# A change to a kernel

A Trainium2 kernel in raw Bass. Each change is traced through the code before it is run; then its result is given, and at the end why.

## The inputs

From the reference program:

~~~python
D_MODEL = 1024
BATCH = 1
SEQ = 512
DEPTH = 1
N_META = 16
RWKV_HEAD_DIM = 64
RWKV_HEADS = D_MODEL // RWKV_HEAD_DIM
RWKV_WIDTH = RWKV_HEADS * RWKV_HEAD_DIM
DECAY_LORA = 64
AAA_LORA = 64
GATE_LORA = 160
RWKV_LN_EPS = 64e-5
DIFF_HEAD_DIM = 64
DIFF_HEADS = D_MODEL // (2 * DIFF_HEAD_DIM)
DIFF_V_DIM = 2 * DIFF_HEAD_DIM
DIFF_QK_WIDTH = 2 * DIFF_HEADS * DIFF_HEAD_DIM
DIFF_V_WIDTH = DIFF_HEADS * DIFF_V_DIM
ROPE_THETA = 500000.0
ROPE_DIM = DIFF_HEAD_DIM // 4
D_FF = 4 * D_MODEL
N_BRANCH = 2
Q_BLOCK = 128
NORM_EPS = 1e-5
SUBLN_EPS = 1e-5
RWKV_COLS = 3 * RWKV_WIDTH + DECAY_LORA + AAA_LORA + GATE_LORA
DIFF_COLS = 2 * DIFF_QK_WIDTH + DIFF_V_WIDTH
GATE_COLS = N_BRANCH * D_MODEL
N_IN = RWKV_COLS + DIFF_COLS + GATE_COLS
_first_inputs = first_inputs
_narrow_inputs = first_inputs
CHUNK = 64
GDN_HEADS = 4
GDN_DK = 128
GDN_DV = 128
CONV_W = 4
GLA_HEADS = 4
GLA_DK = 64
GLA_DV = 128
GLA_RANK = 16
GLA_NORMALIZER = 16.0
HGRN_HEADS = 4
HGRN_EXPAND = 128
def setup_inputs(seed=0):
    out = dict(first_inputs(seed))
    for name, value in second_inputs(seed + 1).items():
        if name != "x":
            out[name + "_2"] = value
    for name, value in third_inputs(seed + 2).items():
        if name != "x":
            out[name + "_3"] = value
    return out
def setup_inputs(seed=0):
    import zlib
    import numpy as np
    out = dict(_drawn_inputs(seed))
    spreads = {}
    factors = {'gdn_dt_bias_2': 5.397,
     'norm_gain_3': 8.0,
     'b_forget_3': 8.0,
     'fox_qk_gain_3': 8.0,
     'moba_qk_gain_3': 8.0,
     'swa_qk_gain_3': 8.0,
     'sinks_3': 64.0,
     'rel_bias_3': 8.0}
    for name, (base, spread) in spreads.items():
        noise = np.random.default_rng([zlib.crc32(name.encode()), seed]).standard_normal(out[name].shape)
        drawn = base * np.exp(spread * noise) if base else spread * noise
        out[name] = __import__('jax').numpy.asarray(drawn.astype(out[name].dtype))
    for name, factor in factors.items():
        out[name] = (out[name] * factor).astype(out[name].dtype)
    return out
~~~

## The kernel

This version passes the check below. Parts that the changes do not touch are left out, as marked.

~~~python
import math
import numpy as np
import concourse.bass as bass
from concourse import mybir
F32 = mybir.dt.float32
F32R = mybir.dt.float32r
BF16 = mybir.dt.bfloat16
ALU = mybir.AluOpType
ACT = mybir.ActivationFunctionType
AXX = mybir.AxisListType.X
MUL, ADD, SUB, MAX, MIN = ALU.mult, ALU.add, ALU.subtract, ALU.max, ALU.min
RING = 5
U32 = mybir.dt.uint32
SLAB = 1024
T1, T2, META = 528, 512, 16
CH, NCH = 88, 6
# ... lines 17 to 20 left out
def constants():
# ... lines 22 to 30 left out
    for l in LEVELS:
        same = (i[:, None] // (2 * l)) == (i[None, :] // (2 * l))
        up = same & (i[:, None] % (2 * l) < l) & (i[None, :] % (2 * l) >= l)
# ... lines 34 to 41 left out
    pos = np.arange(T1, dtype=np.float32)
# ... lines 43 to 64 left out
    bk = np.where(d < 16, d, large)
# ... lines 66 to 70 left out
    off, out = 0, {}
# ... lines 72 to 77 left out
    P = {}
    def vec(name, a):
        a = np.asarray(a, np.float32).reshape(-1)
        P[name] = a.reshape(-1, 128).T
# ... lines 82 to 85 left out
        P[name] = z
    def rep(name, a):
        P[name] = np.broadcast_to(np.asarray(a, np.float32).reshape(1, -1), (128, np.asarray(a).size))
# ... lines 89 to 129 left out
def pack_weights(I):
    A = lambda n: np.asarray(I[n], np.float32).reshape(np.asarray(I[n]).shape[-2:]) if np.asarray(I[n]).ndim == 3 else np.asarray(I[n], np.float32)
# ... lines 132 to 150 left out
    at = {}
    off = 0
    for n, s in zip("aq ak av be dt ag bq bk bv lr bg cq cf ci cg ma mb mc".split(),
                    (512, 512, 512, 4, 4, 512, 256, 256, 512, 16, 512, 512, 512, 512, 512, 1024, 1024, 1024)):
        at[n] = w[:, off:off + s]
# ... lines 156 to 173 left out
    for group in range(4):
        experts = range(4 * group, 4 * group + 4)
# ... lines 176 to 181 left out
    at, off = {}, 0
    for n, s in zip("fq fk fv ff fg mq mk mv mg sq sk sv sg wq wk wv wg".split(),
                    (256, 256, 256, 4, 256, 256, 256, 256, 256, 256, 256, 256, 256, 256, 128, 128, 256)):
        at[n] = w[:, off:off + s]
# ... lines 186 to 203 left out
def slots():
# ... lines 205 to 218 left out
class Book:
    def __init__(self, nc, known):
        self.nc, self.known, self.now, self.sems, self.count = nc, known, {}, {}, {}
# ... lines 222 to 225 left out
    def up(self, sem, event, by=1):
        self.count[sem] = self.count.get(sem, 0) + by
        self.now[event] = (sem, self.count[sem])
        return self.sem(sem), by
    def at(self, *event):
        sem, n = self.known[event] if self.known else ("con", 1)
        return self.sem(sem), n
    def put(self, key, value):
        self.now[key] = value
    def get(self, key, default):
        return self.known[key] if self.known else default
class Engine:
    def __init__(self, nc, eng, book, step):
        self.nc, self.eng, self.book, self.step, self.seen, self.work = nc, eng, book, step, {}, []
        self.beside, self.place, self.owed, self.alone = iter(()), None, None, False
    def wait_ge(self, sem, n):
        if self.seen.get(sem.num, 0) < n:
            self.settle()
            self.seen[sem.num] = n
            self.eng.wait_ge(sem, n)
    def own(self, ins, event):
        sem = self.of(event)
        ins.then_inc(*self.book.up(sem, event))
        self.last = self.owed = (sem, self.book.count[sem])
# ... lines 250 to 257 left out
    def ready(self):
        self.settle()
        self.alone = False
        return self.eng
# ... lines 262 to 278 left out
        for _ in range(beside):
            next(self.beside, None)
        for _ in range(work):
# ... lines 282 to 311 left out
        self.own(self.ready().activation(out, a, f, bias=bias, scale=scale, accum_out=accum), event)
# ... lines 313 to 315 left out
    def copy(self, out, a, *event, scale=1.0):
        self.own(self.ready().activation(out, a, ACT.Copy, scale=scale), event)
class Vector(Engine):
    def tt(self, out, a, b, op, *event):
        self.own(self.ready().tensor_tensor(out, a, b, op), event)
    def ts(self, out, a, s1, s2, op0, op1, *event):
        if op1 is None:
            self.own(self.ready().tensor_scalar(out, a, s1, None, op0), event)
        else:
            self.own(self.ready().tensor_scalar(out, a, s1, s2, op0, op1), event)
    def stt(self, out, a, s, b, op0, op1, *event):
        self.own(self.ready().scalar_tensor_tensor(out=out, in0=a, scalar=s, in1=b, op0=op0, op1=op1), event)
    def cp(self, out, a, *event):
        self.own(self.ready().tensor_copy(out, a), event)
# ... lines 330 to 334 left out
        self.own(self.ready().tensor_reduce(out, a, AXX, op, negate=neg), event)
# ... lines 336 to 341 left out
class Tensor(Engine):
    def __init__(self, nc, eng, book, ps, ring, ident):
        super().__init__(nc, eng, book, "pe")
        self.ps, self.ring, self.ident = ps, ring, ident
        self.free, self.nbank, self.kept, self.slabs = [None] * 8, 0, set(), []
    def bank(self, n, *emptied):
# ... lines 348 to 351 left out
        for i in range(b, b + n):
            if self.free[i]:
                self.wait_ge(*self.book.at(*self.free[i]))
# ... lines 355 to 361 left out
    def slab(self, off, *done, size=SLAB):
# ... lines 363 to 366 left out
    def mm(self, out, l, r, start=True, stop=True, skip=False):
        self.last_ins = self.eng.matmul(out, l, r, start=start, stop=stop, skip_group_check=skip)
# ... lines 369 to 371 left out
    def did(self, *event):
        sem = self.of(event)
        self.last_ins.then_inc(*self.book.up(sem, event))
        self.last = (sem, self.book.count[sem])
    def also(self, *event):
        self.book.put(event, self.last)
    def colsum(self, event, emptied, ones, srcs, T, of=()):
# ... lines 379 to 391 left out
def view(ps, b, n, T, m0=0, m1=128):
# ... lines 393 to 397 left out
class Memory:
    def __init__(self, nc, arena, ring, at):
        self.nc, self.arena, self.top, self.at, self.made = nc, arena, 0, at, {}
        self.limit = arena.shape[1]
        self.ring = ring
# ... lines 403 to 407 left out
    def rounded(self, ap, width):
        name, c0, n = ap.tensor.name, ap.offset, ap.shape[1]
        out = []
        for c in range(c0, c0 + n, width):
            if (name, c, width) not in self.made:
                self.made[name, c, width] = self.nc.alloc_sbuf_tensor_at(
                    f"{name}_{c}_{width}", [128, width], F32R, offset=self.at[name] + 4 * c)
            out.append(self.made[name, c, width])
        return out
# ... lines 417 to 421 left out
        return self.nc.alloc_sbuf_tensor_at(f"{name}_{c}_whole", [128, n], U32, offset=self.at[name] + 4 * c)
class Run:
    def __init__(self, K, name, offs, hi, behind=None):
        self.name, self.offs, self.behind = name, offs, behind
        self.highs, self.lows, self.after, self.then = 0, 0, [], None
# ... lines 427 to 438 stand in the diff
        return
    n, raw, low = raw_of(K, run, i)
    A.wait_ge(*landed(K, n))
    if i >= len(run.hi):
        A.wait_ge(*K.book.at("slab", run.name, i - len(run.hi)))
    elif run.behind:
        A.wait_ge(*K.book.at(*run.behind[i]))
    A.copy(run.hi[i % len(run.hi)][:, 0:run.offs[i][1]], raw, "hi", run.name, i)
def dve_lo(K, run, i):
    V = K.V
    if i >= len(run.offs):
        return
    n, raw, low = raw_of(K, run, i)
    V.wait_ge(*K.book.at("hi", run.name, i))
    V.tt(low, raw, run.hi[i % len(run.hi)][:, 0:run.offs[i][1]], SUB, "lo", run.name, i)
HALF = SLAB // 2
def pe_half(K, run, off):
    P, i = K.P, len(run.offs)
    run.offs.append((off, HALF))
    n, raw = P.slab(off, "slab", run.name, i, size=HALF)
    P.wait_ge(*K.book.at("lo", run.name, i))
    lo, hi = K.halves[n % RING]
    return (lambda k: hi[:, 128 * k:128 * k + 128]), (lambda k: lo[:, 128 * k:128 * k + 128]), ("slab", run.name, i)
def pool_half(K, run):
    G, i = K.G, run.lows
    run.lows += 1
    n, raw, _ = raw_of(K, run, i)
    lo, hi = K.halves[n % RING]
# ... lines 467 to 496 left out
def pe_weights(K, run, i):
    P = K.P
    off, size = run.offs[i]
    n, raw = P.slab(off, "slab", run.name, i, size=size)
    P.wait_ge(*K.book.at("lo", run.name, i))
    hi = run.hi[i % len(run.hi)]
    return (lambda k: hi[:, 128 * k:128 * k + 128]), (lambda k: K.ring_r[n % RING][:, 128 * k:128 * k + 128])
def pe_two3(K, first, second, xh, xl, of):
    P, T, todo = K.P, xh[0].shape[1], []
    for wh, wl, emptied, m in (first, second):
# ... lines 507 to 509 left out
        for n, (wh, wl, out, m) in enumerate(todo):
# ... lines 511 to 514 left out
    P, T = K.P, src.shape[1]
    P.wait_ge(*K.book.at(*of))
    P.mm(K.ps[:, 512 * b:512 * b + T], K.c["ones"], src, k == 0, k == 7)
def pe_lin3(K, run, i, emptied, xh, xl, of=(), nk=8, x0=0):
    P, T = K.P, xh[0].shape[1]
    n = 2 if T > 512 else 1
    wh, wl = pe_weights(K, run, i)
# ... lines 522 to 528 left out
def pe_lin(K, off, done, emptied, x, T, m=128, of=()):
    P = K.P
# ... lines 531 to 540 left out
def out_of(K, n, T, *emptied, m0=0, m1=128):
    return view(K.ps, K.book.get(("bank",) + emptied, 0), n, T, m0, m1)
def bank_of(K, *emptied):
    return K.book.get(("bank",) + emptied, 0)
def act_squares(K, name, x, sq, T, of=()):
    A = K.A
# ... lines 547 to 550 left out
def pe_sum8(K, name, sq, T, of=None):
# ... lines 552 to 554 left out
    A, n = K.A, 2 if T > 512 else 1
# ... lines 556 to 558 left out
def dve_rms(K, name, x, wcol, out, T, rs, o0=0):
    V = K.V
# ... lines 561 to 563 left out
def pe_lnorm(K, name, x, sq, T, of=()):
    P = K.P
    P.colsum(("mean", name), ("centred", name, 7), K.c["ones"], [x[:, k * T:(k + 1) * T] for k in range(8)], T, of)
    pe_sum8(K, name, sq, T)
def dve_centre(K, name, x, T):
    V, n = K.V, 1
    V.wait_ge(*K.book.at("mean", name))
    for k in range(8):
        xs = x[:, k * T:(k + 1) * T]
# ... lines 573 to 577 left out
def dve_lnorm_parts(K, name, x, g, b_, hi, lo, T, rs):
    V = K.V
    dve_centre(K, name, x, T)
    V.wait_ge(*K.book.at("root", name))
    for k in range(8):
        xs = x[:, k * T:(k + 1) * T]
# ... lines 584 to 586 left out
def dve_lnorm(K, name, x, g, b_, out, T, rs):
    V = K.V
    dve_centre(K, name, x, T)
    V.wait_ge(*K.book.at("root", name))
    for k in range(8):
        xs = x[:, k * T:(k + 1) * T]
        V.stt(xs, xs, g[:, k:k + 1], rs, MUL, MUL)
        V.ts(out[:, k * T:(k + 1) * T], xs, b_[:, k:k + 1], None, ADD, None, "normed", name, k)
def run_of(off, n, size=SLAB):
    return [(off + i * size, size) for i in range(n)]
def memory1(K):
    M, T, m = K.mem, T1, Bag()
# ... lines 599 to 604 left out
    late, M.limit = M.limit, M.arena.shape[1]
    M.top = m.mark
# ... lines 607 to 612 left out
    m.at, m.bt = m.pads[0][:, 0:T], m.pads[1][:, 0:T]
    m.sets = []
    for _ in range(2):
# ... lines 616 to 623 left out
    d.q, d.k, d.t1, d.t2, d.V, d.O = M(T), M(T), M(T), M(T), M(5 * 128), M(T)
    d.P = [M(T) for _ in range(4)]
# ... lines 626 to 630 left out
    for _ in range(2):
# ... lines 632 to 639 left out
    M.limit = late
    M.top = m.mark
    m.hx_r, m.lx_r = [[q[:, META:T] for q in x] for x in (m.hh_r, m.h_r)]
    T = T2
    m.orw, m.od, m.oyh, m.oy, m.odh = [M(8 * T) for _ in range(5)]
    M.top = (max(M.top, unit) + 7) // 8 * 8
    m.sg = [M(T) for _ in range(6)]
    wh = [M(1024) for _ in range(3)]
# ... lines 648 to 651 left out
    M.top = m.mark + 8 * T
# ... lines 653 to 656 left out
    up, down = run_of(91 * SLAB, 32), run_of(123 * SLAB, 32)
    wh = wh[1:3] + wh[0:1]
# ... lines 659 to 662 left out
    M.top = m.base + 8 * 512
# ... lines 664 to 674 left out
def blk(K, b, ci, rows=slice(0, CH), w=CH):
    o = 512 * (b + ci // 3) + (ci % 3) * w
    return K.ps[rows, o:o + w]
def part(K, b, ci, k, n, w=32):
    return K.ps[k:k + n, 512 * b + w * ci:512 * b + w * ci + w]
def pe_rwkv(K, m):
    P, at, ps, p, c, T = K.P, K.book.at, K.ps, K.p, K.c, T1
# ... lines 682 to 745 left out
    for hp in range(8):
# ... lines 747 to 769 left out
        for nme, l, r in (("Ak", m.kt, m.at), ("Mb", m.bt, d.rt), ("Mk", m.kt, d.rt)):
            b2 = [P.bank(2, "rw_masked", nme, hp, hh) for hh in range(2)]
            for ci in range(NCH):
                S = slice(CH * ci, CH * ci + CH)
# ... lines 774 to 862 left out
        by = P.bank(2, "rw_y", hp)
        P.keep(by, 2)
        P.wait_ge(*at("rw_wt", hp))
        for ci in range(NCH):
            S = slice(CH * ci, CH * ci + CH)
# ... lines 868 to 906 left out
    P.place = None
# ... lines 908 to 924 left out
    for _ in P.beside:
# ... lines 926 to 930 left out
    A, at, ps, p, T = K.A, K.book.at, K.ps, K.p, T1
# ... lines 932 to 965 left out
        A.act(m.e, m.cum, ACT.Exp, scale=EH)
# ... lines 967 to 1001 left out
        for _ in range(7):
# ... lines 1003 to 1050 left out
    A.place = None
# ... lines 1052 to 1057 left out
    for _ in A.beside:
# ... lines 1059 to 1063 left out
    V, at, ps, p, c, T = K.V, K.book.at, K.ps, K.p, K.c, T1
# ... lines 1065 to 1147 left out
        for _ in range(4):
# ... lines 1149 to 1227 left out
    V.place = None
    for _ in range(8):
        V.advance_both()
    V.drain()
    for _ in V.beside:
# ... lines 1233 to 1241 left out
    P, at, ps, c, T, d = K.P, K.book.at, K.ps, K.c, T1, m.df
# ... lines 1243 to 1333 left out
def act_diff(K, m):
    A, at, ps, c, T, d = K.A, K.book.at, K.ps, K.c, T1, m.df
# ... lines 1336 to 1346 left out
    def values(hd, i):
# ... lines 1348 to 1352 left out
        last = ("df_wt", hd, i)
# ... lines 1354 to 1371 left out
        for _ in range(3):
# ... lines 1373 to 1396 left out
    V, at, ps, c, p, T, d, lam = K.V, K.book.at, K.ps, K.c, K.p, T1, m.df, m.lam
# ... lines 1398 to 1438 left out
        for _ in range(3 + 2):
# ... lines 1440 to 1450 left out
def pool_heads(K, m, oy, od):
    G, at, T = K.G, K.book.at, T1
    for taken, what, i in m.wr.after:
        while m.wr.lows < min(taken + 3, len(m.wr.offs)):
            pool_half(K, m.wr)
        S = slice(T2 * i, T2 * i + T2)
        if what == "od":
            G.wait_ge(*at("df_od", i))
            G.ready().dma_start(od[:, S], m.df.t1[:, META:T]).then_inc(*K.book.up("od_kept", ("od_kept", i), by=16))
        else:
            G.wait_ge(*at("rw_out", i))
            G.ready().dma_start(oy[:, S], m.fin[0][:, META:T]).then_inc(*K.book.up("oy_kept", ("oy_kept", i), by=16))
    while m.wr.lows < len(m.wr.offs):
        pool_half(K, m.wr)
    G.wait_ge(*at("end", "pe", "heads"))
    G.wait_ge(*at("end", "act", "heads"))
    G.wait_ge(*at("end", "dve", "heads"))
    G.wait_ge(*at("oy_kept", 7))
    for n in range(2):
        S = slice(4 * n * T2, 4 * n * T2 + 4 * T2)
        G.ready().dma_start(m.oy[:, S], oy[:, S]).then_inc(*K.book.up("oy_in%d" % n, ("oy_in", n), by=16))
    G.wait_ge(*at("od_kept", 7))
    G.ready().dma_start(m.od, od).then_inc(*K.book.up("od_in", ("od_in",), by=16))
# ... lines 1474 to 1490 left out
def act_gates(K, m):
    A, at, T = K.A, K.book.at, T2
    act_first(K, m.wg)
    A.wait_ge(*at("end", "pe", "heads"))
    A.wait_ge(*at("end", "dve", "heads"))
    for k in range(8):
        act_next(K, m.wg, k)
        A.wait_ge(*at("slab", "gates", k))
# ... lines 1499 to 1513 left out
def act_widened(K, m, k):
    A, xs, T = K.A, m.orw[:, k * T2:k * T2 + T2], T2
# ... lines 1516 to 1518 left out
def dve_gates(K, m):
    V, at, T = K.V, K.book.at, T2
    V.wait_ge(*at("end", "pe", "heads"))
    V.wait_ge(*at("end", "act", "heads"))
# ... lines 1523 to 1535 left out
    for k in range(8):
        S = slice(k * T, k * T + T)
# ... lines 1538 to 1544 left out
        V.wait_ge(*at("slab", "gates", branch_slab(k)))
# ... lines 1546 to 1549 left out
    for k in range(8):
        xs = m.orw[:, k * T:k * T + T]
# ... lines 1552 to 1557 left out
        V.wait_ge(*at("slab", "gates", 26 + k))
# ... lines 1559 to 1562 left out
    V = K.V
    V.wait_ge(*K.book.at("h2_hi", k))
    V.stt(m.lx_r[k], m.orw[:, k * T2:k * T2 + T2], K.p["nmlp"][:, k:k + 1], m.hx_r[k], MUL, SUB, "h2_low", k)
def pool_gates(K, m):
    G, at, T = K.G, K.book.at, T2
    for k in range(8):
        S = slice(k * T, k * T + T)
# ... lines 1570 to 1578 left out
def pe_mlp(K, m):
    P, at, T = K.P, K.book.at, T2
    i = 0
    for half in range(2):
# ... lines 1583 to 1587 left out
        for k in range(8):
# ... lines 1589 to 1598 left out
            if half:
                for kk in (k - 1,) if k < 7 else (6, 7):
# ... lines 1601 to 1604 left out
                    if kk >= 0:
                        S = slice(kk * T2, kk * T2 + T2)
# ... lines 1607 to 1613 left out
def act_mlp(K, m):
    A, at, T = K.A, K.book.at, T2
    i = 0
    for half in range(2):
        for k in range(16):
            S = slice(k * T, k * T + T)
# ... lines 1620 to 1636 left out
def act_squared(K, m, half, k):
    A, S = K.A, slice(k * T2, k * T2 + T2)
    A.wait_ge(*K.book.at("relu", half, k))
    if half and k == 0:
        A.wait_ge(*K.book.at("slab", "mlp", 31))
    A.act(m.Hl[:, S], m.rl[k % 2], ACT.Square, "H_sq", half, k)
    A.copy(m.Hh_r[k][:], m.Hl[:, S], "H_hi", half, k)
def act_finished(K, m, k):
    A, xs = K.A, m.orw[:, k * T2:k * T2 + T2]
# ... lines 1646 to 1648 left out
def dve_mlp(K, m):
    V, at, T, p = K.V, K.book.at, T2, K.p
    i = 0
    for half in range(2):
        for k in range(16):
# ... lines 1654 to 1658 left out
            V.wait_ge(*at("slab", "mlp", i))
# ... lines 1660 to 1663 left out
        for k in range(8):
            xs = m.orw[:, k * T:k * T + T]
# ... lines 1666 to 1670 left out
            V.wait_ge(*at("slab", "mlp", i - 1))
            V.tt(xs, xs, out_of(K, 1, T, "h3", half, k), ADD, "h3", half, k)
    V.stage_end("dve", "block1")
def dve_hidden(K, m, half, k):
    V, S = K.V, slice(k * T2, k * T2 + T2)
# ... lines 1676 to 1689 left out
def dve_block1(K, m):
    V, T = K.V, T1
    V.wait_ge(*K.book.at("root", "mix"))
    for k in range(9):
        if k < 8:
            S = slice(k * T, k * T + T)
# ... lines 1696 to 1706 left out
def memory2(K, x):
    M, T, m = K.mem, T2, Bag()
    m.x, m.start = x, M.top
    m.h, m.O, m.rs = M(8 * T), M(12 * T), M(T)
    mark = M.top
    m.LR = M(T)
    m.G = {n: M(16) for n in ("be", "nbe", "v", "sp", "g", "cu", "to", "ec", "el", "eks", "bec", "ea", "s", "s2")}
# ... lines 1714 to 1716 left out
    U.q, U.k, U.v, U.g, U.er, U.D, U.DT, U.A, U.AT, U.XT = [M(T) for _ in range(10)]
    U.M, U.VB, U.KB, U.KS, U.qi, U.u, U.wT, U.n0, U.n1 = [M(T) for _ in range(9)]
# ... lines 1719 to 1726 left out
    m.V, m.Gt, m.acc = [M(T) for _ in range(2)], [M(T) for _ in range(2)], [M(T) for _ in range(2)]
    m.Sg, m.el = [M(128) for _ in range(2)], M(8)
    m.L = {n: M(4) for n in ("m", "e", "r", "lb", "om", "llb", "l1")}
    M.top = (M.top + 7) // 8 * 8
    m.spare, m.sg = M.top, m.rs
    m.hh = [M(T) for _ in range(6)] + [K.c["rst88"][:, 0:T], K.c["oh"]]
    m.hh_r = [M.rounded(q, T)[0] for q in m.hh]
    wh = [K.p[n] for n in ("w2a2", "g2a", "g2b")] + [K.c["cossin"][:, 0:1024]]
    m.wx = Run(K, "mixers", [], wh)
    w0 = N1 * SLAB
    M.top = mark
    m.Oh, m.bg = M(12 * T), M(24 * T)
    assert M.top <= m.spare
    m.h_r, m.O_r, m.Oh_r, m.y_r = [M.rounded(q, T) for q in (m.h, m.O, m.Oh, x)]
    m.wb = Run(K, "branches", [(w0 + 46 * SLAB + k * (SLAB + 512), 512) for k in range(24)] + run_of(w0 + 81 * SLAB, 8),
# ... lines 1742 to 1756 stand in the diff
    m.st = M(64)
# ... lines 1758 to 1764 stand in the diff
def bc4(ap):
    return ap.unsqueeze(1).to_broadcast([128, 4, 128])
def v4(ap):
    return ap.rearrange("p (j t) -> p j t", j=4)
# ... lines 1769 to 1790 left out
        for _ in s:
            pass
ORDER = "ddddddddlddldldddllldllddldlldldllddldldgldgdldglgldglglddglgldlldldlddldldlddlldldlddldlddllddlddlllldllgddlglddgldgldgldgdglddgllddllllldldddlldllldddldlddldllddlglldgdldlgdgdldglgdlggldldldllddddldldldlddldllldllldldgldgldgldlgdgdldgdgldgllddlddldllddlddldlldldddllllldgldddgldglddlgdlgldgdldgldldgllddldldlddldddlldllddddldddlllgllllglllglglgdldddgglldgdldddddlddllldddddddddd"
def pe_mixers(K, m):
    P, at, ps, c, p, T, U, W = K.P, K.book.at, K.ps, K.c, K.p, T2, m.U, m.W
    w0 = N1 * SLAB
    s16 = c["sel16"].rearrange("p (e j) -> p e j", e=16)
    def bk(b):
        return ps[:, 512 * b:512 * b + 512]
# ... lines 1800 to 1835 left out
        wh, wl, over = pe_half(K, m.wx, w0 + half * HALF)
# ... lines 1837 to 1852 left out
        P.last_ins = P.eng.transpose(bk(b)[:, 24:32], m.LR[32:40, J4[3]], c["ident"][32:40, 32:40])
# ... lines 1854 to 2040 left out
        off = w0 + 17 * SLAB
# ... lines 2042 to 2077 left out
def act_mixers(K, m, bg):
    A, at, ps, c, p, T, U, W, G = K.A, K.book.at, K.ps, K.c, K.p, T2, m.U, m.W, m.G
    def bk(*emptied):
        b = bank_of(K, *emptied)
        return ps[:, 512 * b:512 * b + 512]
# ... lines 2083 to 2102 left out
    def gate_out():
        if made:
# ... lines 2105 to 2109 left out
            A.ready().dma_start(bg[:, i * T:i * T + T], m.sg).then_inc(*K.book.up("b_kept", ("b_kept", i), by=16))
# ... lines 2111 to 2243 left out
        A.act(x, x, ACT.Exp, scale=-1.0)
# ... lines 2245 to 2308 left out
def dve_mixers(K, m):
    V, at, ps, c, p, T, U, W, G = K.V, K.book.at, K.ps, K.c, K.p, T2, m.U, m.W, m.G
    def bk(*emptied):
        b = bank_of(K, *emptied)
        return ps[:, 512 * b:512 * b + 512]
# ... lines 2314 to 2320 left out
    ready = set()
# ... lines 2322 to 2561 left out
def pool_mixers(K, m):
    G, at, W = K.G, K.book.at, m.W
# ... lines 2564 to 2567 left out
    G.wait_ge(*at("end", "dve", "block1"))
# ... lines 2569 to 2597 left out
def act_branches(K, m):
    A, at, T = K.A, K.book.at, T2
    act_first(K, m.wb)
    A.tables(ACT.Sigmoid)
    A.wait_ge(*at("end", "pe", "mixers"))
    A.wait_ge(*at("end", "dve", "mixers"))
    A.wait_ge(*at("end", "pool", "mixers"))
# ... lines 2605 to 2613 left out
def dve_branches(K, m):
    V, at, T = K.V, K.book.at, T2
    dve_first(K, m.wb)
    split_dve(V, m.Oh_r[11][:], m.O[:, 11 * T:12 * T], m.O_r[11][:], "b_Osplit", 11)
    V.wait_ge(*at("end", "pe", "mixers"))
    V.wait_ge(*at("end", "act", "mixers"))
    V.wait_ge(*at("end", "pool", "mixers"))
# ... lines 2621 to 2623 left out
    for k in range(8):
        ys = m.x[:, k * T:k * T + T]
        for br in range(3):
            dve_next(K, m.wb, i)
            V.wait_ge(*at("b_sigma", i))
            V.wait_ge(*at("slab", "branches", i))
# ... lines 2630 to 2642 left out
    for k in range(8):
# ... lines 2644 to 2649 left out
        V.wait_ge(*at("slab", "branches", 24 + k))
# ... lines 2651 to 2653 left out
def pool_branches(K, m, bg):
    G, at, T = K.G, K.book.at, T2
    G.wait_ge(*at("end", "pe", "mixers"))
    G.wait_ge(*at("end", "act", "mixers"))
    G.wait_ge(*at("end", "dve", "mixers"))
    G.wait_ge(*at("b_kept", 23))
    for n in range(4):
        k0, k1 = GATE_PART.index(n), 8 - GATE_PART[::-1].index(n)
        S = slice(3 * k0 * T, 3 * k1 * T)
        G.ready().dma_start(m.bg[:, S], bg[:, S]).then_inc(*K.book.up("b_gates%d" % n, ("b_gates", n), by=16))
# ... lines 2664 to 2666 left out
BLOCKS, PAIRS, EQ = 7, 4, ALU.is_equal
def pe_experts(K, m):
    P, at, ps, c, T = K.P, K.book.at, K.ps, K.c, T2
    def bk(b):
        return ps[:, 512 * b:512 * b + 512]
# ... lines 2672 to 2700 left out
                    yield
    def placed(g):
        P.wait_ge(*at("e_hot", g))
        P.wait_ge(*at("x_tl", 1, 3))
        for k in range(8):
# ... lines 2706 to 2724 stand in the diff
            i = 24 * b + 4 * e + q
# ... lines 2726 to 2732 stand in the diff
    def turn(b, e):
        P.wait_ge(*at("e_gated", b, e))
        o, x = P.bank(1, "e_H", b, e), m.esg[e]
        for f in range(2):
            P.tr(bk(o)[:, 128 * f:128 * f + 128], x[:, 128 * f:128 * f + 128])
        P.did("e_turn", b, e)
    def down(b):
# ... lines 2740 to 2742 left out
        for kk in range(8):
            i = 24 * b + 16 + kk
            wh, wl = weights(i)
            e, S = kk // 2, slice(128 * (kk % 2), 128 * (kk % 2) + 128)
            P.wait_ge(*at("e_H", b, e))
            for n in range(2):
                C = slice(512 * n, 512 * n + 512)
                P.mm3([bk(out[n])], m.Hh_r[e][:, S], m.Hl_r[e][:, S], wh[:, C], wl[:, C], kk == 0, kk == 7)
            P.did("slab", "experts", i)
# ... lines 2752 to 2756 left out
    for n, _ in enumerate(turned()):
# ... lines 2758 to 2762 left out
    for b in range(BLOCKS):
# ... lines 2764 to 2769 left out
        if b % 2 and b // 2 + 1 < PAIRS:
# ... lines 2771 to 2780 left out
    P.stage_end("pe", "experts")
def act_experts(K, m, yd):
    A, at, T = K.A, K.book.at, T2
# ... lines 2784 to 2787 left out
    A.wait_ge(*at("end", "pe", "branches"))
    A.wait_ge(*at("end", "dve", "branches"))
# ... lines 2790 to 2793 left out
        for j in range(4):
            for n, x in (("h", m.xt_r), ("l", m.xl_r)):
                A.wait_ge(*at("x_tr" + n, half, j))
                A.copy(x[j][:, 512 * half:512 * half + 512], out_of(K, 1, T, "x_t" + n, half, j), "x_t" + n, half, j)
# ... lines 2798 to 2804 stand in the diff
    placed(0, range(8))
    for b in range(BLOCKS):
        i = 24 * b
        for e in range(4):
            for q in range(4):
                act_next(K, m.we, i)
                i += 1
            A.wait_ge(*at("slab", "experts", i - 1))
# ... lines 2813 to 2815 left out
        if b % 2 and b // 2 + 1 < PAIRS:
            placed(b // 2 + 1, range(0, 8, 2))
        for kk in range(8):
            act_next(K, m.we, i)
# ... lines 2820 to 2822 left out
        A.wait_ge(*at("slab", "experts", i - 1))
        if b > 1:
            A.wait_ge(*at("e_st", b - 2))
        A.copy(m.ysb[b % 2][:, 0:512], out_of(K, 1, T, "e_y", b, 0), "e_y", b, 0)
        A.wait_ge(*at("e_y", b, 1))
        A.ready().dma_start(yd[128 * b:128 * b + 128, :], m.ysb[b % 2]).then_inc(*K.book.up("yst%d" % (b % 2), ("e_st", b), by=16))
# ... lines 2829 to 2836 left out
    A.stage_end("act", "experts")
def dve_experts(K, m):
    V, at, T, R, p = K.V, K.book.at, T2, m.R, K.p
    dve_first(K, m.we)
    V.wait_ge(*at("root", "ln1"))
    for k in range(9):
        if k < 8:
            S = slice(k * T, k * T + T)
            V.stt(m.x[:, S], m.h[:, S], p["ln1_g"][:, k:k + 1], m.rs, MUL, MUL, "ln1_g", k)
        if k:
            V.wait_ge(*at("e_xhi", k - 1))
            V.stt(m.x_r[k - 1][:], m.x[:, (k - 1) * T:k * T], p["ln1_b"][:, k - 1:k], m.xh_r[k - 1][:], ADD, SUB, "e_xlow", k - 1)
    V.wait_ge(*at("end", "pe", "branches"))
    V.wait_ge(*at("end", "act", "branches"))
# ... lines 2851 to 2857 stand in the diff
    def turned(b, e):
        V.wait_ge(*at("e_Hhi", b, e))
        V.tt(m.Hl_r[e][:], out_of(K, 1, 256, "e_H", b, e), m.Hh_r[e][:], SUB, "e_H", b, e)
    dve_group(K, m)
# ... lines 2862 to 2868 stand in the diff
            for q in range(4):
                dve_next(K, m.we, i)
                i += 1
# ... lines 2872 to 2877 stand in the diff
            if b == BLOCKS - 1:
                S = slice(1024 * e, 1024 * e + 1024)
                V.tt(m.h[:, S], m.xl_r[e][:], m.xt_r[e][:], ADD)
        if b % 2 and b // 2 + 1 < PAIRS:
# ... lines 2882 to 2890 stand in the diff
            if kk == 2:
                turned(b, 3)
        if b == BLOCKS - 1:
            dve_no_tables(K, m.third)
        V.wait_ge(*at("slab", "experts", i - 1))
        if b > 1:
            V.wait_ge(*at("e_st", b - 2))
        V.cp(m.ysb[b % 2][:, 512:1024], out_of(K, 1, T, "e_y", b, 1), "e_y", b, 1)
    dve_tables(K, m.third)
    for j in range(4):
        V.wait_ge(*at("e_got", j))
        V.stt(m.yt[j], m.h[:, 1024 * j:1024 * j + 1024], ALPHA, m.yt[j], MUL, ADD)
        for h in range(2):
            V.own(V.ready().bn_stats(m.st[:, 6 * h:6 * h + 6], m.yt[j][:, 512 * h:512 * h + 512]), ())
        s = m.st[:, 16 + 4 * j:20 + 4 * j]
        V.own(V.ready().bn_aggr(s[:, 0:2], m.st[:, 0:12]), ())
        V.ts(s[:, 2:3], s[:, 0:1], -1.0, None, MUL, None, "e_bn", j)
    V.stage_end("dve", "experts")
def dve_group(K, m):
    V, at, R, p = K.V, K.book.at, m.R, K.p
    V.wait_ge(*at("r_turn"))
    V.cp(R["sc"], out_of(K, 1, 64, "r_got"), "r_got")
# ... lines 2913 to 2915 left out
    first = True
    for a in range(4):
        for b_ in range(a + 1, 4):
            V.tt(gs if first else tmp, sel[a], sel[b_], ADD)
            if not first:
                V.tt(gs, gs, tmp, MAX)
            first = False
# ... lines 2923 to 2932 left out
def dve_slots(K, m, pos):
    V, at, R, p = K.V, K.book.at, m.R, K.p
# ... lines 2935 to 2938 left out
    for j in range(1, 4):
        before, here, all_ = cu[:, 12 + 4 * j:16 + 4 * j], cu[:, 4 * j:4 * j + 4], cu[:, 16 + 4 * j:20 + 4 * j]
# ... lines 2941 to 2957 left out
def dve_shares(K, m):
    V, at, R, p = K.V, K.book.at, m.R, K.p
    cu, pos, row = R["cnt"][:, 0:32], R["cnt"][:, 48:52], R["cnt"][:, 52:55]
    upto, which = R["gs"][:, 21:24], R["gs"][:, 32:44]
    for j in range(3):
        V.ts(which[:, 4 * j:4 * j + 3], upto, j + 0.5, None, ALU.is_lt, None)
        V.red(row[:, j:j + 1], which[:, 4 * j:4 * j + 3], ADD)
        V.stt(row[:, j:j + 1], row[:, j:j + 1], 24.0, m.slots["row"], MUL, ADD)
    V.cp(m.place[:, 0:7], R["cnt"][:, 48:55], "r_place")
# ... lines 2967 to 2988 left out
def pool_experts(K, m, table, wall, slots, yd):
    G, at = K.G, K.book.at
    G.wait_ge(*at("end", "dve", "branches"))
    G.ready().dma_start(m.slot, slots).then_inc(*K.book.up("r_slots", ("r_slots",), by=16))
# ... lines 2993 to 3003 stand in the diff
        G.wait_ge(*at("e_st", b))
    for j in range(4):
        G.ready().indirect_dma_start(m.yt[j], None, yd, bass.IndirectOffsetOnAxis(ap=m.place[:, j:j + 1], axis=0)).then_inc(
            *K.book.up("got%d" % j, ("e_got", j), by=16))
def pe_block2(K, m):
    K.P.wait_ge(*K.book.at("con_late"))
    pe_sum8(K, "ln0", m.O, T2)
# ... lines 3011 to 3013 left out
def act_block2(K, m, bg, yd):
    K.A.wait_ge(*K.book.at("end", "dve", "block1"))
    A, at, T = K.A, K.book.at, T2
    act_squares(K, "ln0", m.x, m.O, T, [("centred", "ln0", k) for k in range(8)])
# ... lines 3018 to 3025 left out
def dve_block2(K, m):
    K.V.wait_ge(*K.book.at("con_late"))
    V, at, T = K.V, K.book.at, T2
# ... lines 3029 to 3033 left out
    for k in range(9):
        if k < 8:
            xs = m.x[:, k * T:k * T + T]
# ... lines 3037 to 3049 left out
    M, T, m = K.mem, T2, Bag()
# ... lines 3051 to 3058 left out
    for _ in range(2):
        d = Bag()
        d.q, d.k, d.V, d.g, d.s0, d.s1, d.P0, d.P1, d.t0, d.t1, d.t2, d.t3 = [M(T) for _ in range(12)]
        d.sc, d.P, d.t = M(64), (d.P0, d.P1, d.s0, d.s1), (d.t0, d.t1, d.t2, d.t3)
# ... lines 3063 to 3065 left out
    M.top = (M.top + 7) // 8 * 8
# ... lines 3067 to 3071 left out
    M.top = m.start
# ... lines 3073 to 3088 left out
        for _ in s:
# ... lines 3090 to 3092 left out
    P = K.P
# ... lines 3094 to 3113 left out
def pe_block3(K, m):
    P, at, ps, c, T = K.P, K.book.at, K.ps, K.c, T2
    w0 = (N1 + 185) * SLAB
    s16 = c["sel16"].rearrange("p (e j) -> p e j", e=16)
    def bk(b):
        return ps[:, 512 * b:512 * b + 512]
# ... lines 3120 to 3151 left out
        kind, (d, V, vcol), hd = KIND[t], of_tile(m, t), 2 * (t % 2)
# ... lines 3153 to 3198 left out
        off = w0 + SLAB
# ... lines 3200 to 3245 left out
        off = w0 + 17 * SLAB
# ... lines 3247 to 3290 left out
def act_block3(K, m):
    A, at, ps, c, p, T = K.A, K.book.at, K.ps, K.c, K.p, T2
    def bk(*emptied):
        b = bank_of(K, *emptied)
        return ps[:, 512 * b:512 * b + 512]
# ... lines 3296 to 3402 left out
    for k in range(8):
        xs = m.x[:, k * T:k * T + T]
# ... lines 3405 to 3415 left out
def dve_block3(K, m):
    V, at, ps, c, p, T = K.V, K.book.at, K.ps, K.c, K.p, T2
    s16 = c["sel16"].rearrange("p (e j) -> p e j", e=16)
    def bk(*emptied):
        b = bank_of(K, *emptied)
        return ps[:, 512 * b:512 * b + 512]
# ... lines 3422 to 3471 left out
    def finish(t, last, d):
        V.wait_ge(*at(*last))
# ... lines 3474 to 3493 left out
    def sticks(t):
# ... lines 3495 to 3500 left out
        for r in range(2):
# ... lines 3502 to 3513 left out
            for j in range(4):
                W = 512 - 128 * j
                w0 = d.t[j % 2]
# ... lines 3517 to 3541 left out
    ready = []
# ... lines 3543 to 3558 left out
    for k in range(8):
        xs = m.x[:, k * T:k * T + T]
        V.wait_ge(*at("out_lin", k))
        V.tt(xs, xs, out_of(K, 1, T, "out_sum", k), ADD, "out_sum", k)
def pool_block3(K, m, skew):
# ... lines 3564 to 3566 left out
    for i in range(8):
        W, skewed = m.vec[i].shape[1], "skewed%d" % i
        G.wait_ge(*K.book.at("tb_v", i))
        G.ready().dma_start(skew[i][0:128 * W].rearrange("(p w) -> p w", w=W), m.vec[i]).then_inc(*K.book.up(skewed, (skewed, i), by=16))
    for i in range(8):
# ... lines 3572 to 3575 left out
        G.ready().dma_start(m.table[i][:, 0:n], line).then_inc(*K.book.up(table, (table, i), by=16))
    while m.wz.lows < len(m.wz.offs):
        pool_half(K, m.wz)
def layout_engines(nc, book, xT, out, con, par, wall, slots, at, blocks=(1, 2, 3)):
# ... lines 3580 to 3582 left out
    ring = nc.alloc_sbuf_tensor("ring", [128, RING * SLAB], F32)
    assert nc.sbuf_base == at0 + 4 * RING * SLAB
    at1 = nc.sbuf_base
    nfree = (nc.sbuf_bytes_remaining - 64) // 4 // 8 * 8
    arena = nc.alloc_sbuf_tensor("arena", [128, nfree], F32)
    psum = nc.alloc_psum_tensor("psum", [128, 4096], F32)
    K.ps, K.ring = psum, ring
# ... lines 3590 to 3595 stand in the diff
    late = at["ncon"] - early
    K.mem.limit -= late
    cb, pb, cl = K.mem(early), K.mem(at["npar"]), arena[:, nfree - late:nfree]
    for k, (o, n) in at["con"].items():
        K.c[k] = cl[:, o - early:o - early + n] if k in LATE else cb[:, o:o + n]
# ... lines 3601 to 3605 left out
    eps = K.mem(8)
    K.c["ident16"], K.c["negm16"] = [K.mem.halved(K.mem(64)) for _ in range(2)]
    small = (("eps5", 1e-5), ("eps6", 1e-6), ("epsgn", 64e-5), ("one", 1.0), ("tiny", 1e-37))
    for i, (k, v) in enumerate(small):
        K.c[k] = eps[:, i:i + 1]
# ... lines 3611 to 3616 stand in the diff
    oy = nc.dram_tensor("oy", [128, 8 * T2], F32, kind="Internal").ap()
    yd = nc.dram_tensor("yd", [896, 1024], F32, kind="Internal").ap()
    bg = nc.dram_tensor("bg", [128, 24 * T2], F32, kind="Internal").ap()
    skew = [nc.dram_tensor(f"skew{i}", [128 * 640], F32, kind="Internal").ap() for i in range(8)]
    with nc.Block() as block:
        @block.tensor
        def _(eng):
            K.P = Tensor(nc, eng, book, psum, ring, K.c["ident"])
# ... lines 3625 to 3629 left out
            if 2 in blocks:
                pe_block2(K, m2)
# ... lines 3632 to 3634 left out
        def _(eng):
            K.A = Scalar(nc, eng, book, "act")
# ... lines 3637 to 3641 left out
            if 2 in blocks:
                act_block2(K, m2, bg, yd)
# ... lines 3644 to 3646 left out
        def _(eng):
# ... lines 3648 to 3654 left out
            if 2 in blocks:
                dve_block2(K, m2)
# ... lines 3657 to 3659 left out
        def _(eng):
            K.G = Vector(nc, eng, book, "pool")
            def late_constants():
                n = late - 512
                eng.dma_start(cl[:, 0:n], con[:, early:early + n]).then_inc(*book.up("con_late", ("con_late",), by=16))
            def table():
                K.G.wait_ge(*book.at("end", "pe", "branches"))
                K.G.wait_ge(*book.at("end", "dve", "branches"))
                o, n = at["con"]["oh"]
                eng.dma_start(K.c["oh"], con[:, o:o + n]).then_inc(*book.up("con_oh", ("con_oh",), by=16))
            if 1 in blocks:
                pool_block1(K, m1, oy, od, late_constants)
            if 2 in blocks:
                pool_block2(K, m2, bg, table, wall, slots, yd)
# ... lines 3674 to 3676 left out
        def _(eng):
            sp = Engine(nc, eng, book, "sp")
            eng.dma_start(cb, con[:, 0:early]).then_inc(*book.up("con", ("con",), by=16))
            eng.dma_start(pb, par).then_inc(*book.up("par", ("par",), by=16))
            if 1 in blocks:
                eng.dma_start(m1.hres, xT).then_inc(*book.up("x_in", ("x_in",), by=16))
# ... lines 3683 to 3695 stand in the diff
            sp.wait_ge(*book.at("out_sum", 7))
            eng.dma_start(out, m1.out).then_inc(*book.up("stored", ("stored",), by=16))
            sp.wait_ge(*book.at("stored"))
def program(nc, scratch, xT, out, con, par, wall, slots, at, blocks=(1, 2, 3)):
    first = Book(scratch[0], {})
    layout_engines(scratch[0], first, *scratch[1:], at, blocks)
    second = Book(nc, first.now)
    layout_engines(nc, second, xT, out, con, par, wall, slots, at, blocks)
    assert second.now == first.now
# ... lines 3705 to 3735 left out
~~~

## The check

Each version is built for the chip and then run in the instruction-level simulator with its race detector on. The run must end, and the outputs must be finite and agree with the reference within bounds. A version can fail by a data race, a semaphore race, a deadlock, NaN or inf, wrong values, a read of memory that it has not written, or a refusal by the build. The simulator fills memory that was never written with NaN and refuses most reads of bytes that still belong to an earlier tile.

## Change 1, to the kernel above

~~~diff
--- before.py
+++ after.py
@@ -427,12 +427,24 @@
         self.hi = [K.mem.rounded(q, SLAB)[0] for q in hi]
 def slab_at(K, *done):
     return K.book.get(("slab",) + done, 0)
+def slot_of(K, n):
+    first = K.book.now.get(("slab", "slab", "experts", 0))
+    if first is not None and first <= n < first + len(K.m2.we.offs):
+        i = (n - first) % len(K.raw)
+        return (first + i) % RING if i < RING else i
+    return n % RING
+def emptied_by(K, slabs):
+    last, out = {}, []
+    for n in range(len(slabs)):
+        out.append(last.get(slot_of(K, n)))
+        last[slot_of(K, n)] = n
+    return out
 def landed(K, n):
-    return K.book.at("slot%d" % (n % RING), n)
+    return K.book.at("slot%d" % slot_of(K, n), n)
 def raw_of(K, run, i):
     n = slab_at(K, "slab", run.name, i)
     size = run.offs[i][1]
-    return n, K.ring[:, n % RING * SLAB:n % RING * SLAB + size], K.ring_r[n % RING][:, 0:size]
+    return n, K.raw[slot_of(K, n)][:, 0:size], K.ring_r[slot_of(K, n)][:, 0:size]
 def act_hi(K, run, i):
     A = K.A
     if i >= len(run.offs):
@@ -1742,15 +1754,15 @@
                wh)
     M.top = mark
     m.xh = m.O[:, 0:8 * T]
-    m.xt, m.xs, m.hot, m.ysb = M(8 * T), M(16 * T), M(4 * T), [M(1024) for _ in range(2)]
+    m.xt, m.xs, free, m.hot, m.ysb = M(8 * T), M(8 * T), [M(SLAB) for _ in range(5)], M(2 * T), [M(1024) for _ in range(2)]
     m.xt_r, m.xl_r = M.rounded(m.xt, 1024), M.rounded(m.h, 1024)
     m.xs_r, m.hot_r = M.rounded(m.xs, 512), M.rounded(m.hot, 256)
     m.yt = [M.arena[:, M.top - 5120 + 1024 * j:M.top - 4096 + 1024 * j] for j in range(4)]
     m.Hh_r, m.Hl_r = M.rounded(m.O[:, 0:2 * T], 256), M.rounded(m.O[:, 4 * T:6 * T], 256)
     m.esg = [m.O[:, 8 * T + 256 * i:8 * T + 256 * i + 256] for i in range(4)]
-    wh = [M(1024), M(1024), m.O[:, 10 * T:12 * T]]
+    wh = [M(1024), M(1024), m.O[:, 10 * T:12 * T]] + free[:2]
     m.x_r, m.xh_r = M.rounded(x, T), M.rounded(m.xh, T)
-    m.we = Run(K, "experts", run_of(w0 + 89 * SLAB, 96) + [(None, SLAB)] * 72, wh, [("b_sum", 23)] * 3)
+    m.we = Run(K, "experts", run_of(w0 + 89 * SLAB, 96) + [(None, SLAB)] * 72, wh, [("b_sum", 23)] * 5)
     m.wrh, m.wrl = M.rounded(M(256), 128)
     m.w4h, m.w4l = M.rounded(M(32), 16)
     m.R = {n: M(64) for n in ("sc", "sel", "gs", "tmp", "f", "kp", "w", "cnt")}
@@ -1758,7 +1770,9 @@
     m.place = M.whole(M(8))
     m.cT = M(T)
     m.sw = [M(4) for _ in range(2)]
-    s = m.slot = M(292)
+    s = m.slot = M(296)[:, 0:292]
+    m.soon = free[2:] + [M(SLAB)]
+    m.late = [x[:, SLAB * i:SLAB * i + SLAB] for i in range(4)] + [m.O[:, 2 * T:4 * T], m.O[:, 6 * T:8 * T]]
     m.slots = {"number": s[:, 0:256], "first": s[:, 256:272], "over": s[:, 272:288], "row": s[:, 288:289]}
     M.top = m.start
     return m
@@ -2706,19 +2720,19 @@
             b = P.bank(1, "e_xs", g, k)
             for n, xt in enumerate((m.xt_r, m.xl_r)):
                 for j in range(4):
-                    P.mm(bk(b)[:, 256 * n:256 * n + 256], xt[j][:, 128 * k:128 * k + 128], m.hot_r[4 * (g % 2) + j][:], j == 0, j == 3)
+                    P.mm(bk(b)[:, 256 * n:256 * n + 256], xt[j][:, 128 * k:128 * k + 128], m.hot_r[j][:], j == 0, j == 3)
             P.did("e_xsum", g, k)
     def rows(b):
         P.wait_ge(*at("r_w4"))
         o, S = P.bank(1, "e_rows", b), slice(128 * (b % 2), 128 * (b % 2) + 128)
         for n, w in enumerate((m.w4h, m.w4l)):
             for j in range(4):
-                P.mm(bk(o)[:, 0:4], m.hot_r[4 * (b // 2 % 2) + j][:, S], w[:, 4 * j:4 * j + 4], n == 0 and j == 0, n == 1 and j == 3)
+                P.mm(bk(o)[:, 0:4], m.hot_r[j][:, S], w[:, 4 * j:4 * j + 4], n == 0 and j == 0, n == 1 and j == 3)
         P.did("e_rowed", b)
     def weights(i):
         n, raw = P.slab(m.we.offs[i][0], "slab", "experts", i)
         P.wait_ge(*at("lo", "experts", i))
-        return m.we.hi[i % 3], K.ring_r[n % RING]
+        return m.we.hi[i % len(m.we.hi)], K.ring_r[slot_of(K, n)]
     def up(b, e):
         o, lo = P.bank(1, "e_gated", b, e), 128 * (b % 2)
         for q in range(4):
@@ -2726,7 +2740,7 @@
             wh, wl = weights(i)
             for h in range(2):
                 k, C = 2 * q + h, slice(512 * h, 512 * h + 512)
-                xs = m.xs_r[8 * (b // 2 % 2) + k]
+                xs = m.xs_r[k]
                 P.wait_ge(*at("e_xs", b // 2, k))
                 P.mm3([bk(o)], xs[:, lo:lo + 128], xs[:, 256 + lo:384 + lo], wh[:, C], wl[:, C], k == 0, k == 7)
             P.did("slab", "experts", i)
@@ -2798,7 +2812,7 @@
     def placed(g, ks):
         for k in ks:
             A.wait_ge(*at("e_xsum", g, k))
-            A.copy(m.xs_r[8 * (g % 2) + k][:], out_of(K, 1, T, "e_xs", g, k), "e_xs", g, k)
+            A.copy(m.xs_r[k][:], out_of(K, 1, T, "e_xs", g, k), "e_xs", g, k)
     def turned(b, e):
         A.wait_ge(*at("e_turn", b, e))
         A.copy(m.Hh_r[e][:], out_of(K, 1, 256, "e_H", b, e), "e_Hhi", b, e)
@@ -2851,7 +2865,7 @@
     pos = R["cnt"][:, 48:52]
     def hot(g):
         for j in range(4):
-            V.ts(m.hot_r[4 * (g % 2) + j][:], m.slots["number"], pos[:, j:j + 1], -256.0 * g, SUB, EQ, *(("e_hot", g) if j == 3 else ()))
+            V.ts(m.hot_r[j][:], m.slots["number"], pos[:, j:j + 1], -256.0 * g, SUB, EQ, *(("e_hot", g) if j == 3 else ()))
     def gated(b, e):
         V.wait_ge(*at("e_silu", b, e))
         V.stt(m.esg[e], m.esg[e], m.sw[b % 2][:, e:e + 1], out_of(K, 1, 512, "e_gated", b, e)[:, 256:512], MUL, MUL, "e_gated", b, e)
@@ -2862,7 +2876,6 @@
     dve_slots(K, m, pos)
     hot(0)
     dve_shares(K, m)
-    hot(1)
     for b in range(BLOCKS):
         i = 24 * b
         for e in range(4):
@@ -2872,6 +2885,8 @@
             if e == 0:
                 V.wait_ge(*at("e_rowed", b))
                 V.cp(m.sw[b % 2], out_of(K, 1, 4, "e_rows", b), "e_rows", b)
+                if b % 2 and b // 2 + 1 < PAIRS:
+                    hot(b // 2 + 1)
             gated(b, e)
             if e:
                 turned(b, e - 1)
@@ -2882,9 +2897,7 @@
             g = b // 2 + 1
             for k in range(1, 8, 2):
                 V.wait_ge(*at("e_xsum", g, k))
-                V.cp(m.xs_r[8 * (g % 2) + k][:], out_of(K, 1, T, "e_xs", g, k), "e_xs", g, k)
-            if g + 1 < PAIRS:
-                hot(g + 1)
+                V.cp(m.xs_r[k][:], out_of(K, 1, T, "e_xs", g, k), "e_xs", g, k)
         for kk in range(8):
             dve_next(K, m.we, i)
             i += 1
@@ -2993,11 +3006,12 @@
     table()
     G.wait_ge(*at("r_place"))
     by_row = wall.rearrange("p (s c) -> (p s) c", c=SLAB)
+    before = emptied_by(K, K.P.slabs)
     for n, (off, size, done) in enumerate(K.P.slabs):
         if off is None:
-            slot = n % RING
-            G.wait_ge(*at(*K.P.slabs[n - RING][2]))
-            G.ready().indirect_dma_start(K.ring[:, slot * SLAB:slot * SLAB + SLAB], None, by_row,
+            slot = slot_of(K, n)
+            G.wait_ge(*at(*K.P.slabs[before[n]][2]))
+            G.ready().indirect_dma_start(K.raw[slot], None, by_row,
                                      bass.IndirectOffsetOnAxis(ap=m.place[:, 4 + (done[2] - 96) // 24:5 + (done[2] - 96) // 24], axis=0),
                                      element_offset=(done[2] - 96) % 24 * SLAB).then_inc(*K.book.up("gslot%d" % slot, ("slot%d" % slot, n), by=16))
     for b in range(BLOCKS):
@@ -3590,6 +3604,7 @@
     K.mem = Memory(nc, arena, ring, {"ring": at0, "arena": at1})
     K.ring_r = K.mem.rounded(ring[:, :], SLAB)
     half = K.mem.rounded(ring[:, :], HALF)
+    K.raw = [ring[:, n * SLAB:n * SLAB + SLAB] for n in range(RING)]
     K.halves = [half[2 * n:2 * n + 2] for n in range(RING)]
     K.c, K.p = {}, {}
     early = min(at["con"][k][0] for k in LATE)
@@ -3611,6 +3626,9 @@
     m1 = memory1(K)
     m2 = memory2(K, m1.out)
     m2.floor = m1.floor
+    K.m2 = m2
+    K.raw += m2.soon + m2.late
+    K.ring_r += [K.mem.rounded(q, SLAB)[0] for q in m2.soon + m2.late]
     K.mem.limit += at["con"]["sel16"][0] - early
     m3 = m2.third = memory3(K, m1.out)
     od = nc.dram_tensor("od", [128, 8 * T2], F32, kind="Internal").ap()
@@ -3683,13 +3701,19 @@
             else:
                 eng.dma_start(m1.out, xT).then_inc(*book.up("x_in", ("x_in",), by=16))
             slabs = K.P.slabs
+            before = emptied_by(K, slabs)
             for n, (off, size, done) in enumerate(slabs):
-                if n >= RING and off is not None:
-                    sp.wait_ge(*book.at(*slabs[n - RING][2]))
                 if off is None:
                     continue
-                slot = n % RING
-                eng.dma_start(ring[:, slot * SLAB:slot * SLAB + size], wall[:, off:off + size]).then_inc(*book.up("slot%d" % slot, ("slot%d" % slot, n), by=16))
+                slot = slot_of(K, n)
+                if before[n] is not None:
+                    sp.wait_ge(*book.at(*slabs[before[n]][2]))
+                elif slot >= RING + len(m2.soon):
+                    sp.wait_ge(*book.at("x_trl", 1, 3))
+                elif slot >= RING:
+                    for e in ("pe", "act", "dve"):
+                        sp.wait_ge(*book.at("end", e, "branches"))
+                eng.dma_start(K.raw[slot][:, 0:size], wall[:, off:off + size]).then_inc(*book.up("slot%d" % slot, ("slot%d" % slot, n), by=16))
                 if slabs[n][2] == ("slab", "gates", 27):
                     sp.wait_ge(*book.at("merged", 7))
                     eng.dma_start(m1.orw.rearrange("p (k t) -> p k t", t=T2), xT.rearrange("p (k t) -> p k t", t=T1)[:, :, META:T1]).then_inc(*book.up("x_again", ("x_again",), by=16))
~~~

### Trace

1. The diff, hunk by hunk.
- `slot_of` maps expert slabs onto `len(K.raw)` slots and all others onto `n % RING`. `emptied_by` finds each slot's previous user. `landed` and `raw_of` use `slot_of`.
- memory2: `xs` 16T to 8T, `hot` 4T to 2T, five 1024-column buffers `free`. `wh` grows from 3 to 5 and `behind` likewise. `slot` becomes `M(296)[:, 0:292]`. `m.soon` has 4 buffers and `m.late` has 6.
- PE: `hot_r[j]`, `xs_r[k]`, `hi[i % 5]`, `ring_r[slot_of]`.
- ACT and DVE: `xs_r[k]` single; `hot(g)` single and moved to `e == 0` of odd `b`; `hot(1)` before the loop removed.
- Pool and SP: the emptied waits use `before[n]`; SP gains first-use waits.
- Layout: `K.raw`, `K.m2`, extended `K.ring_r`.

2. Slot numbers. `K.raw` has 5 + 4 + 6 = 15 entries. Expert slab i takes j = i % 15: for j < 5 slot `(first + j) % 5`, else slot j. Trips: i = 0..4 take the five ring slots, each last used five slabs earlier; i = 5..8 take `soon`; i = 9..14 take `late`; i = 15 returns to the slot of i = 0. There are 168 slabs = 11*15 + 3, so the last is j = 2. The next slab is n = first + 168, slot `(first + 3) % 5`, whose last user is i = 153. `emptied_by` records exactly that, so the return to block 3 is covered.

3. Is `first` known when an engine asks? `P.slab` assigns n under `("slab",) + done`, the key `slab_at` reads. Its body is left out. The tensor block is traced first, and `weights` calls `slot_of` after `P.slab`. Slabs before the experts are below `first` on either branch. In the scratch pass `get` returns 0, a valid slot. The passes look up the same key in `now`, so the final equality assert has no new reason to differ.

4. Landing semaphores. SP increments `slot%d`, Pool increments `gslot%d`, both under the event `("slot%d", n)`. `landed` builds the name with `slot_of`, as both producers do. For i = 96, j = 6: Pool waits for the done event of slab 81, which SP loaded into slot 6, then fills it. One transfer per slot is in flight, because PE's done follows `lo`, which follows `hi`, which follows the landing. That fits the DMA page of the Trainium skill, where only a full count of 16 means data landed and in-flight transfers should not share a semaphore. Up to 20 new names appear; `Book.sem` is left out, so the total cannot be formed.

5. Layout from `mark`, T = 512. `xt` [0,8T), `xs` [8T,16T), `free` [16T,26T), `hot` [26T,28T), `ysb` [28T,32T), two `wh` [32T,36T). The old sum 8+16+4+4 equals the new 8+8+10+2+4, so later offsets stay. Growth at the tail is 4 + 1024 columns, about 4.1 KiB per partition. The total cannot be formed from printed lines. 296 is a multiple of 8, so the last buffer stays aligned.

6. `hi[3]` and `hi[4]` are [16T,20T), inside `m.bg`. Is a gate still read there? `act_hi` waits for `behind[i]`, `("b_sum", 23)`, the last gated sum, and `behind` now has five entries. Later use i ≥ 5 waits for slab i - 5, whose reader used that same `hi`. Closed.

7. `soon`: three buffers are [20T,26T), again `bg`; the fourth lies beyond `slot`. The first SP write waits for the end of branches on pe, act and dve. The gate loads were consumed by these engines, so their completion is implied. Could SP stall something needed for those ends? The branch slabs precede the experts' in SP's list, and i = 0..4 are issued before this wait. No cycle.

8. `yt` starts at `M.top - 5120`, that is [22T,30T): it overlaps `free[3]`, `free[4]`, `hot` and `ysb[0]`. Pool writes it after `e_st` for every block. `e_st` 6 is issued by ACT after `slab experts 167`, so every weight slot and hot matrix has been read. `ysb[0]` has been stored. The overlap is safe.

9. `late` covers x and O[2T:4T], O[6T:8T]. `Hh` is O[0:2T], `Hl` O[4T:6T], `esg` O[8T:10T], `hi[2]` O[10T:12T]: disjoint. Readers of x and xh include the transposes, and SP waits for `x_trl` 1,3, the last in ACT's order half, j, h then l. Matmuls complete in program order, so the earlier transposes are covered. The router's reads of `x_r` and `xh_r` stand in left-out lines beside `turned()`; whether one follows the last transpose is not printed. The residual at the last block comes from `xt_r` and `xl_r`, not from x, so overwriting x loses nothing there.

10. `hot` single. Is PE still reading group g-1 when DVE writes g? At b = 1, e = 0, DVE waits for `e_rowed` 1, then writes group 1. Block 1's rows are the last use of group 0's hot columns, and group 0's placement precedes them on PE. At b = 3 and 5 groups 2 and 3 follow; b = 6 uses group 3. PE's `placed(g)` waits for `e_hot` g, produced early in the block. No cycle on the printed lines.

11. `xs` single. ACT's even copies come after `slab experts i - 1` at e = 3, i - 1 = 24b + 15, the last up-projection slab of b. DVE's odd copies follow `gated(b, 3)`, which waits for `e_silu` b,3, itself after the same slab. Both writers are ordered behind the last read, and the next up waits for `e_xs`. Eight tiles of 512 fit 8T; four hot tiles of 256 fit 2T.

12. Block 3 table vectors (`m.vec`) are written in part by DVE near the end of the experts (`dve_no_tables`, `dve_tables`). Their addresses are in left-out lines, so an overlap with the tail buffer or `late` is neither shown nor excluded.

13. Weighing: no fault is found on the printed lines. The riskiest new access is SP's load into x and O while PE could still read them, closed for the transposes by `sp.wait_ge(*book.at("x_trl", 1, 3))`. Residual doubts are router order, table placement and semaphore count. The forecast is a pass.

Verdict before the run: it passes the check (chance of passing: 69 in 100).

### Result

The version passed the check.

## Why change 1 passed

A near version was refused by the build:

~~~text
AssertionError: SBUF tensor arena_41908_1024_209 offset=204624 not aligned to 32
  line 3756, in kernel: program(nc, [scratch, *tensors(scratch, arrays)], *tensors(nc, arrays), at)
  line 3725, in program: layout_engines(scratch[0], first, *scratch[1:], at, blocks)
  line 3631, in layout_engines: K.ring_r += [K.mem.rounded(q, SLAB)[0] for q in m2.soon + m2.late]
  line 413, in rounded: self.made[name, c, width] = self.nc.alloc_sbuf_tensor_at(
~~~

From that version to this one:

~~~diff
--- before.py
+++ after.py
@@ -429,6 +429,6 @@
     return K.book.get(("slab",) + done, 0)
 def slot_of(K, n):
-    first = slab_at(K, "slab", "experts", 0)
-    if K.book.known and first <= n < first + len(K.m2.we.offs):
+    first = K.book.now.get(("slab", "slab", "experts", 0))
+    if first is not None and first <= n < first + len(K.m2.we.offs):
         i = (n - first) % len(K.raw)
         return (first + i) % RING if i < RING else i
@@ -1771,5 +1771,5 @@
     m.cT = M(T)
     m.sw = [M(4) for _ in range(2)]
-    s = m.slot = M(292)
+    s = m.slot = M(296)[:, 0:292]
     m.soon = free[2:] + [M(SLAB)]
     m.late = [x[:, SLAB * i:SLAB * i + SLAB] for i in range(4)] + [m.O[:, 2 * T:4 * T], m.O[:, 6 * T:8 * T]]
~~~

The build could most easily have broken at the tail of the arena. `m.soon = free[2:] + [M(SLAB)]` takes its last buffer straight after `m.slot`, and `K.mem.rounded` then makes that buffer an SBUF tensor of its own. The rule comes from the message: such an offset must be a multiple of 32 bytes. It is the builder's allocator rule. The Trainium skill's SBUF page asks only for element alignment of an operand, so it does not decide the case.

In the near version `s = m.slot = M(292)` took 1168 bytes, which is 36 * 32 + 16. The buffer began at column 41908, offset 204624 = 6394 * 32 + 16, and was refused. `M(296)[:, 0:292]` takes 1184 bytes = 37 * 32. The buffer then begins at column 41912, offset 204640 = 6395 * 32. The slice leaves 292 columns for the slot table. The near version also differs in `slot_of`: with `K.book.known` empty in the first pass it gives `n % RING` there, and other slots in the second. By reading, the second pass would then look up slot events that the first never recorded. The build stopped in the first pass, before this could show. In the kernel before the change nothing was allocated after `M(292)` in `memory2`, so a length that is no multiple of 8 columns did no harm.

The message says nothing about the run-time risk: new slots over `x` and `m.O`. There the code orders the first load by `sp.wait_ge(*book.at("x_trl", 1, 3))`, and every reuse by the done event of `slabs[before[n]]`. The clean run agrees with this; a version without those waits is not run.

The trace in hindsight. The forecast was right. Step 5 holds the deciding line, "296 is a multiple of 8, so the last buffer stays aligned", though step 13 ranks another access as riskiest. Its "about 4.1 KiB" is false: 1028 columns are 4112 bytes, 4.02 KiB. The other counts hold: 168 = 11 * 15 + 3, slab 153 for the slot after the experts, slab 81 before 96, 20 new names, `yt` at [22T,30T).

Steps 3, 9, 10, 11 and 12 rested partly on left-out lines: the body of `P.slab`, the router's reads, the order of `rows` and `placed` on PE, `e_silu`, and the block 3 addresses. The pass shows that the space and the semaphore count suffice for the build, and that the race detector found nothing in this run. It settles nothing about the chip.

To carry over. When a change puts a new buffer behind an existing one and makes a tensor of it at a fixed offset, add up the bytes before it and check the builder's 32-byte alignment, since a length that was harmless as the last allocation can then be refused.
